# A change to a kernel

A Trainium2 kernel in Tile for eight cores. Each change is traced through the code before it is run; then its result is given, and at the end why.

## The inputs

From the reference program:

~~~python
D_MODEL = 1024
BATCH = 1
SEQ = 512
DEPTH = 1
SSD_EXPAND = 2
SSD_D_INNER = SSD_EXPAND * D_MODEL
SSD_HEAD_DIM = 64
SSD_HEADS = SSD_D_INNER // SSD_HEAD_DIM
SSD_GROUPS = 4
SSD_HEADS_PER_GROUP = SSD_HEADS // SSD_GROUPS
SSD_STATE = 128
SSD_CONV = 4
SSD_CHUNK = 128
SSD_BC = SSD_GROUPS * SSD_STATE
SSD_XBC = SSD_D_INNER + 2 * SSD_BC
SSD_IN = SSD_D_INNER + SSD_XBC + SSD_HEADS
SGU_WIDTH = D_MODEL
SGU_GROUPS = 8
SGU_GROUP_DIM = SGU_WIDTH // SGU_GROUPS
SGU_CHUNK = 128
SGU_IN = 2 * SGU_WIDTH
N_BRANCH = 2
GATE_IN = N_BRANCH * D_MODEL
IN_COLS = SSD_IN + SGU_IN + GATE_IN
MIX_WIDTH = SSD_D_INNER + SGU_WIDTH
D_FF = 2816
FFN_CONV = 3
NORM_EPS = 1e-6
LN_EPS = 1e-5
kernel_name = "hybrid_ssd_sgu_convffn_block"
~~~

The reference program's inputs, by name, type and shape, before any split over the cores:

~~~text
x: bfloat16 [1, 512, 1024]
norm1_w: bfloat16 [1, 1024]
w_in: bfloat16 [1, 1024, 9248]
b_gate: bfloat16 [1, 2048]
conv_a_w: bfloat16 [1, 4, 3072]
conv_a_b: bfloat16 [1, 3072]
dt_bias: bfloat16 [1, 32]
a_log: bfloat16 [1, 32]
d_skip: bfloat16 [1, 32]
ssd_norm_w: bfloat16 [1, 2048]
uv_b: bfloat16 [1, 2048]
v_ln_w: bfloat16 [1, 1024]
v_ln_b: bfloat16 [1, 1024]
w_spatial: bfloat16 [1, 8, 128, 128]
b_spatial: bfloat16 [1, 8, 128]
w_branch: bfloat16 [1, 3072, 1024]
w_out: bfloat16 [1, 1024, 1024]
norm2_w: bfloat16 [1, 1024]
w_up: bfloat16 [1, 1024, 5632]
conv_f_w: bfloat16 [1, 3, 5632]
conv_f_b: bfloat16 [1, 5632]
w_down: bfloat16 [1, 2816, 1024]
final_norm_w: bfloat16 [1024]
~~~

## The kernel

This version passes the check below.

~~~python
from concourse import mybir, bass
import concourse.tile as tile
from concourse.replica_groups import PhysicalAddress, get_dma_mask_from_physical, logical_to_physical_core_id
F32 = mybir.dt.float32
BF = mybir.dt.bfloat16
AF = mybir.ActivationFunctionType
OP = mybir.AluOpType
RG = [list(range(8))]
AX = mybir.AxisListType
def input_shard_spec():
    ax = ("core_a", "core_b", "hbm")
    return {"x": (None, ax, None), "w_down": (None, ax, None), "w_spatial": (None, ax, None, None), "b_spatial": (None, ax, None)}
def kernel(tc, ins, outs):
    nc = tc.nc
    V, S, G, T, SY = nc.vector, nc.scalar, nc.gpsimd, nc.tensor, nc.sync
    ps_pid = SY.partition_id()
    pg_pid = G.partition_id()
    why = "partition ids are below 8"
    bc_ofs = nc.s_assert_within((ps_pid & 1) * 512 + (ps_pid >> 1) * 128, 0, 896, skip_runtime_bounds_check_because=why)
    gs_g = nc.s_assert_within(pg_pid >> 1, 0, 3, skip_runtime_bounds_check_because=why)
    with tc.sbuf_pool(name="sb", bufs=1) as sb, tc.psum_pool(name="ps", bufs=1) as ps:
        def st(name, shape, dt=BF, tag=None):
            return sb.tile(shape, dt, name=name, tag=tag or name)
        def pt(tag, shape, dt=F32, bufs=1):
            return ps.tile(shape, dt, name=tag, tag=tag, bufs=bufs)
        acc = lambda: pt("acc", [128, 512], F32, 6)
        tpf = lambda: pt("tp", [128, 512], F32, 2)
        tpb = lambda: pt("tp", [128, 1024], BF, 2)
        DEP = mybir.DependencyInfo(mybir.DependencyClass.Sync, mybir.DependencyReason.DATA)
        p, pp = ps_pid, pg_pid
        ET = mybir.EngineType
        with tc.manual_schedule(engines={ET.PE, ET.Activation, ET.DVE, ET.SP, ET.Pool}):
            xs64 = st("xs64", [64, 1024])
            SY.dma_start(xs64[:], ins["x"][0])
            rowsA = st("rowsA", [8, 128])
            win = ins["w_in"][0].rearrange("(k p) c -> p k c", p=128)
            wia = st("wia", [128, 3, 8, 256], tag="tW")
            wbc = st("wbc", [128, 8, 128])
            wx, wz, wg = [wia[:, i] for i in range(3)]
            wv = st("wv", [128, 8, 128])
            wdt = st("wdt", [128, 8, 4])
            wb = st("wb", [128, 24, 1024])
            wbr = ins["w_branch"][0].rearrange("(k p) c -> p k c", p=128)
            for i in range(2):
                (SY, S)[i].dma_start(wb[:, i, :], wbr[:, i, :])
            S.preload_act_table_set("natural_log_exp_and_others")
            SY.dma_start(rowsA[:], ins["norm1_w"][0].rearrange("(k p) -> k p", p=128))
            SY.dma_start(wx, win[:, :, bass.ds(p * 256 + 2048, 256)])
            SY.dma_start(wdt[:], win[:, :, bass.ds(p * 4 + 5120, 4)])
            rowV = st("rowV", [1, 3, 128])
            SY.dma_start(rowV[:, 0], ins["uv_b"][0][bass.ds(p * 128 + 1024, 128)].unsqueeze(0))
            SY.dma_start(rowV[:, 1], ins["v_ln_w"][0][bass.ds(p * 128, 128)].unsqueeze(0))
            SY.dma_start(rowV[:, 2], ins["v_ln_b"][0][bass.ds(p * 128, 128)].unsqueeze(0))
            dtb = st("dtb", [128, 4])
            SY.dma_start(dtb[:], ins["dt_bias"][0][bass.ds(p * 4, 4)].partition_broadcast(128))
            hb = st("hb", [128, 8])
            SY.dma_start(hb[:, 0:4], ins["a_log"][0][bass.ds(p * 4, 4)].partition_broadcast(128))
            cwx = st("cwx", [5, 384])
            cw, cb = ins["conv_a_w"][0], ins["conv_a_b"][0]
            SY.dma_start(cwx[0:4, 0:256], cw[:, bass.ds(p * 256, 256)])
            SY.dma_start(cwx[0:4, 256:384], cw[:, bass.ds(bc_ofs + 2048, 128)])
            rowsB = st("rowsB", [3, 128])
            wz0 = st("wz0", [128, 512])
            V.memset(wz0[:], 0.0)
            ident = st("ident", [128, 128])
            G.memset(ident[:], 0.0)
            G.affine_select(out=ident[:], in_=ident[:], compare_op=OP.not_equal, fill=1.0, base=0,
                            pattern=[[-1, 128]], channel_multiplier=1)
            epsn = st("epsn", [128, 2], F32)
            G.memset(epsn[:, 0:1], 1e-6)
            G.memset(epsn[:, 1:2], 1e-5)
            one1 = st("one1", [128, 1], F32)
            G.memset(one1[:], 1.0)
            nhalf = st("nhalf", [128, 4], F32)
            G.memset(nhalf[:], -0.5)
            ones = st("ones", [128, 128])
            G.memset(ones[:], 1.0)
            triU = st("triU", [128, 128])
            G.memset(triU[:], 1.0)
            G.affine_select(out=triU[:], in_=triU[:], compare_op=OP.is_ge, fill=0.0, base=0,
                            pattern=[[1, 128]], channel_multiplier=-1)
            triS = st("triS", [128, 128])
            G.memset(triS[:], 1.0)
            G.affine_select(out=triS[:], in_=triS[:], compare_op=OP.is_gt, fill=0.0, base=0,
                            pattern=[[-1, 128]], channel_multiplier=1)
            triL = st("triL", [128, 128])
            G.memset(triL[:], 1.0)
            G.affine_select(out=triL[:], in_=triL[:], compare_op=OP.is_ge, fill=0.0, base=0,
                            pattern=[[-1, 128]], channel_multiplier=1)
            xpad = st("xpad", [128, 3, 515])
            G.memset(xpad[:, :, 0:3], 0.0)
            wd = st("wd", [128, 3, 1024])
            G.memset(wd[0:32, 2, :], 0.0)
            acb = lambda: pt("acc", [128, 1024], BF, 6)
            def warm(n, w=None):
                w = w or tpf()
                for _ in range(n):
                    T.matmul(w[:], lhsT=wz0[:, 0:128], rhs=wz0[:], start=True, stop=True)
            def rsqrt(out, in_, scale, eps):
                S.activation(out, in_, AF.Ln, scale=scale, bias=eps)
                S.activation(out, out, AF.Exp, scale=-0.5)
            warm(8)
            junk = st("junk", [128, 1024])
            ss1 = st("ss1", [64, 3], F32)
            S.activation(junk[0:64, 0:512], xs64[:, 0:512], AF.Square, accum_out=ss1[:, 0:1])
            V.scalar_tensor_tensor(junk[0:64, 512:1024], xs64[:, 512:1024], 1.0, xs64[:, 512:1024], op0=OP.mult, op1=OP.mult,
                                   accum_out=ss1[:, 1:2])
            V.tensor_scalar(ss1[:, 1:2], ss1[:, 1:2], 1.0 / 1024, 1e-6, op0=OP.mult, op1=OP.add)
            rsqrt(ss1[:, 2:3], ss1[:, 0:1], 1.0 / 1024, ss1[:, 1:2])
            dr = st("dr", [64, 64])
            V.tensor_scalar(dr[:], ident[0:64, 0:64], ss1[:, 2:3], None, op0=OP.mult)
            ca_ps = tpb()
            T.transpose(ca_ps[:, 0:8], rowsA[:], ident[0:8, 0:8])
            cA = st("cA", [128, 8], F32)
            V.tensor_copy(cA[:], ca_ps[:, 0:8])
            xt_ps = [tpf(), acc()]
            for k in range(8):
                T.matmul(xt_ps[k > 1][:, k * 64:(k + 1) * 64], lhsT=xs64[:, k * 128:(k + 1) * 128], rhs=dr[:], start=True, stop=True)
            n1 = [st("n1%d" % h, [128, 2, 64]) for h in range(4)]
            n1a = [st("n1a%d" % h, [128, 2, 8, 64]) for h in range(4)]
            for h in range(4):
                i_ = xt_ps[h > 0][:, h * 128:(h + 1) * 128].rearrange("p (k t) -> p k t", k=2)
                n1_last = V.tensor_tensor(n1[h][:], i_, cA[:, 2 * h:2 * h + 2].unsqueeze(2).to_broadcast([128, 2, 64]), op=OP.mult)
            x2_ps = tpb()
            for k in range(8):
                T.transpose(x2_ps[:, k * 64:(k + 1) * 64], xs64[:, k * 128:(k + 1) * 128], ident[0:64, 0:64])
            xT2 = st("xT2", [128, 512])
            S.activation(xT2[:], x2_ps[:, 0:512], AF.Copy, scale=2.0)
            def ag(cc, dst, src, recv):
                fd = dst[:] if len(dst.shape) == 3 else dst[:].rearrange("p r k t -> p r (k t)")
                fs_ = src[:] if len(src.shape) == 2 else src[:].rearrange("p k t -> p (k t)")
                return cc.remote_dma_broadcast_einops(fd, fs_, remote_sem=recv, repeat="R p f -> S p R f")
            with tc.collective(replica_groups=RG, shared_outs=[t[:] for t in n1a], sems=4) as cc:
                ii = [cc.remote_dma_broadcast_einops(n1a[h][:], n1[h][:], remote_sem=cc.sems[h], repeat="R p k f -> S p k R f") for h in range(4)]
                for h in range(4):
                    cc.wait_inc(cc.sems[h], ii[h], acquire=[n1a[h][:]])
            d = SY.dma_start(wbc[:], win[:, :, bass.ds(bc_ofs + 4096, 128)])
            tc.add_manual_dep(d.ins, n1_last.ins.name, DEP, reason="the exchange goes first")
            SY.dma_start(cwx[4:5, 0:256], cb[bass.ds(p * 256, 256)].unsqueeze(0))
            SY.dma_start(cwx[4:5, 256:384], cb[bass.ds(bc_ofs + 2048, 128)].unsqueeze(0))
            SY.dma_start(rowsB[0:1, :], ins["uv_b"][0][bass.ds(p * 128, 128)].unsqueeze(0))
            SY.dma_start(rowsB[1:3, :], ins["b_gate"][0][bass.ds(p * 256, 256)].rearrange("(k p) -> k p", p=128))
            SY.dma_start(wz, win[:, :, bass.ds(p * 256, 256)])
            SY.dma_start(wv[:, :, 0:128], win[:, :, bass.ds(p * 128 + 6176, 128)])
            wu = st("wu", [128, 8, 128])
            SY.dma_start(wu[:], win[:, :, bass.ds(p * 128 + 5152, 128)])
            SY.dma_start(hb[:, 4:8], ins["d_skip"][0][bass.ds(p * 4, 4)].partition_broadcast(128))
            wsp = st("wsp", [128, 128])
            SY.dma_start(wsp[:], ins["w_spatial"][0, 0])
            bsp = st("bsp", [1, 128])
            SY.dma_start(bsp[:], ins["b_spatial"][0])
            SY.dma_start(wg, win[:, :, bass.ds(p * 256 + 7200, 256)])
            wo = st("wo", [128, 8, 1024], tag="tO")
            wor = ins["w_out"][0].rearrange("(k p) c -> p k c", p=128)
            TO = [0, 128, 224]
            wup = st("wup", [128, 2, 8, 352], tag="tW")
            wupr = ins["w_up"][0].rearrange("(k p) c -> p k c", p=128)
            wdr = ins["w_down"][0]
            chain = []
            def late(out, in_, after=None):
                d = SY.dma_start(out, in_)
                if len(chain) >= 4:
                    tc.add_manual_dep(d.ins, chain[-4].ins.name, DEP, reason="few weight pieces in flight")
                if after is not None:
                    tc.add_manual_dep(d.ins, after.ins.name, DEP, reason="the exchange goes first")
                chain.append(d)
            rowsL = st("rowsL", [24, 128])
            fwb = st("fwb", [128, 128])
            cfx = st("cfx", [4, 2, 352])
            for i in range(2, 6):
                late(wb[:, i, :], wbr[:, i, :])
            SY.dma_start(rowsL[0:8, :], ins["norm2_w"][0].rearrange("(k p) -> k p", p=128))
            SY.dma_start(rowsL[8:24, :], ins["ssd_norm_w"][0].rearrange("(k p) -> k p", p=128))
            SY.dma_start(cfx[0:3], ins["conv_f_w"][0].rearrange("t (b f) -> t b f", b=2)[:, :, bass.ds(p * 352, 352)])
            SY.dma_start(cfx[3:4], ins["conv_f_b"][0].rearrange("(b f) -> b f", b=2)[:, bass.ds(p * 352, 352)].unsqueeze(0))
            for i in range(6, 24):
                late(wb[:, i, :], wbr[:, i, :])
            for i in range(3):
                late(wo[:, i, :], wor[:, i, :])
            warm(5)
            rv = st("rv", [128, 3, 128])
            vbb, lnw, lnb = [rv[:, i] for i in range(3)]
            cX = st("cX", [128, 3, 8], F32)
            cB = st("cB", [128, 3], F32)
            hp = st("hp", [128, 4], F32)
            S.activation(hp[:], hb[:, 0:4], AF.Exp)
            def column(a, w, o, ks):
                for k in ks:
                    T.matmul(a[:].rearrange("p (r t) -> p r t", r=8), lhsT=w[:, k, o:o + 128], rhs=n1a[k // 2][:, k % 2],
                             start=(k == 0), stop=(k == 7))
            def proj(w, o):
                a = acc()
                column(a, w, o, range(8))
                return a
            tok = lambda k, c: n1a[k // 2][:, k % 2, 2 * c:2 * c + 2].rearrange("p r t -> p (r t)")
            xa = [acc(), acc()]
            pdt = tpf()
            for f in range(4):
                if f == 3:
                    for c in range(4):
                        for k in range(8):
                            T.matmul(pdt[:, 4 * c:4 * c + 4], lhsT=tok(k, c), rhs=wdt[:, k, :], start=(k == 0), stop=(k == 7))
                for j in range(2):
                    column(xa[j], wx, 128 * j, (2 * f, 2 * f + 1))
                if f == 0:
                    rv_ps = acc()
                    T.matmul(rv_ps[:, 0:384], lhsT=ones[0:1, :], rhs=rowV[:].rearrange("p a b -> p (a b)"), start=True, stop=True)
                    S.copy(rv[:].rearrange("p a b -> p (a b)"), rv_ps[:, 0:384])
            cx_ps = tpb()
            for j in range(3):
                T.transpose(cx_ps[:, 8 * j:8 * j + 5], cwx[:, j * 128:(j + 1) * 128], ident[0:5, 0:5])
            T.transpose(cx_ps[:, 64:67], rowsB[:], ident[0:3, 0:3])
            c4 = lambda a: a[:].rearrange("p (c h) -> p c h", c=4)
            dtv = st("dtv", [128, 16], F32)
            dtf = c4(dtv)
            V.tensor_tensor(dtf, pdt[:, 0:16].rearrange("p (c h) -> p c h", c=4), dtb[:].unsqueeze(1).to_broadcast([128, 4, 4]), op=OP.add)
            t0 = st("t0", [128, 16], F32)
            dt = st("dt", [128, 16], F32)
            V.scalar_tensor_tensor(c4(t0), dtf, -1.0, dtf, op0=OP.mult, op1=OP.max)
            S.activation(t0[:], t0[:], AF.Exp, scale=-1.0)
            S.activation(t0[:], t0[:], AF.Ln, bias=one1[:])
            V.tensor_copy(cX[:, :, 0:5], cx_ps[:, 0:24].rearrange("p (j t) -> p j t", j=3)[:, :, 0:5])
            for j in range(2):
                S.copy(xpad[:, j, 3:515], xa[j][:])
            V.tensor_copy(cB[:, 0:1], cx_ps[:, 64:65])
            V.tensor_scalar(cB[:, 1:3], cx_ps[:, 65:67], 0.5, None, op0=OP.mult)
            V.scalar_tensor_tensor(c4(dt), dtf, 0.0, c4(t0), op0=OP.max, op1=OP.add)
            adt = st("adt", [128, 16])
            V.scalar_tensor_tensor(c4(adt), c4(dt), -1.0, hp[:].unsqueeze(1).to_broadcast([128, 4, 4]), op0=OP.mult, op1=OP.mult)
            adtf = st("adtf", [128, 16], F32)
            V.tensor_copy(adtf[:], adt[:])
            Rr = st("Rr", [128, 16, 128], tag="tR")
            E = st("E", [128, 4, 4, 128], tag="tE")
            ea = st("ea", [128, 3, 4, 128], tag="tea")
            for i in range(16):
                if i < 8:
                    V.tensor_scalar(Rr[:, i, :], triU[:], adtf[:, i:i + 1], None, op0=OP.mult)
            for i in range(12, 16):
                G.tensor_scalar(Rr[:, i, :], triU[:], adtf[:, i:i + 1], None, op0=OP.mult)
            dg = st("dg", [128, 4, 128], tag="tD")
            for i in range(4):
                G.tensor_scalar(dg[:, i, :], ident[:], cX[:, 2, i:i + 1], None, op0=OP.mult)
            for i in range(8, 12):
                S.activation(Rr[:, i, :], triU[:], AF.Copy, scale=adtf[:, i:i + 1])
            wspm = st("wspm", [128, 128])
            G.tensor_tensor(wspm[:], wsp[:], triL[:], op=OP.mult)
            dcol = st("dcol", [128, 2], F32)
            hp4 = hb[:, 4:8].rearrange("p (j h) -> p j h", h=2)
            G.tensor_copy(dcol[0:64, :], hp4[0:64, :, 0])
            G.tensor_copy(dcol[64:128, :], hp4[64:128, :, 1])
            dD = st("dD", [128, 2, 128])
            for j in range(2):
                G.tensor_scalar(dD[:, j, :], ident[:], dcol[:, j:j + 1], None, op0=OP.mult)
            cvt = []
            def dconv(j):
                t = sb.tile([128, 512], F32, name="cva", tag="cva", bufs=3)
                V.tensor_scalar(t[:], xpad[:, j, 3:515], cX[:, j, 3:4], cX[:, j, 4:5], op0=OP.mult, op1=OP.add)
                for i in range(3):
                    V.scalar_tensor_tensor(t[:], xpad[:, j, i:i + 512], cX[:, j, i:i + 1], t[:], op0=OP.mult, op1=OP.add)
                cvt.append(t)
            bca = proj(wbc, 0)
            S.copy(xpad[:, 2, 3:515], bca[:])
            pac = tpf()
            T.matmul(pac[:, 0:16], lhsT=triS[:], rhs=adt[:], start=True, stop=True)
            T.matmul(pac[:, 16:32], lhsT=ones[:], rhs=adt[:], start=True, stop=True)
            dex = st("dex", [128, 32], F32)
            S.activation(dex[:], pac[:, 0:32], AF.Exp)
            RR = lambda c: Rr[:, 4 * c:4 * c + 4, :].rearrange("p a b -> p (a b)")
            def decay(c, l, o):
                a = acc()
                T.matmul(a[:], lhsT=l[:], rhs=RR(c), start=True, stop=True)
                S.activation(o.rearrange("p a b -> p (a b)"), a[:], AF.Exp)
            sz = st("sz", [128, 2, 512])
            za = {}
            def zproj(j, ks):
                if ks[0] == 0:
                    za[j] = acc()
                column(za[j], wz, 128 * j, ks)
            for c in range(3):
                decay(c, triS, E[:, c])
                if c:
                    decay(c, ones, ea[:, c - 1])
            decay(3, triS, E[:, 3])
            decay(3, ones, ea[:, 2])
            zproj(0, range(8))
            dconv(0)
            dconv(1)
            fs = st("fs", [128, 6, 4], F32)
            et = lambda c: dex[:, 16 + 4 * c:20 + 4 * c]
            for c, o in ((0, 0), (1, 3), (2, 5)):
                V.tensor_tensor(fs[:, o], dt[:, 4 * c:4 * c + 4], dex[:, 4 * c:4 * c + 4], op=OP.mult)
            V.tensor_tensor(fs[:, 1], fs[:, 0], et(1), op=OP.mult)
            V.tensor_tensor(fs[:, 2], fs[:, 1], et(2), op=OP.mult)
            V.tensor_tensor(fs[:, 4], fs[:, 3], et(2), op=OP.mult)
            S.preload_act_table_set("silu_and_others")
            u = st("u", [128, 512])
            xbc = st("xbc", [128, 2, 512])
            bcm = st("bcm", [128, 512])
            bcx = st("bcx", [128, 2, 512])
            vall = st("vall", [128, 8, 8], F32)
            rc0 = st("rc0", [128, 8, 2, 64])
            rc1 = st("rc1", [128, 8, 64])
            rc2 = [st("rc2%d" % j, [128, 8, 64]) for j in range(2)]
            with tc.collective(replica_groups=RG, shared_outs=[bcx[:], vall[:], rc0[:], rc1[:], rc2[0][:], rc2[1][:]], sems=6) as cc:
                a = acc()
                for i in range(4):
                    T.matmul(a[:], lhsT=dg[:, i, :], rhs=xpad[:, 2, i:i + 512], start=(i == 0), stop=(i == 3))
                for j in range(2):
                    S.activation(xbc[:, j, :], cvt[j][:], AF.Silu)
                S.activation(bcm[:], a[:], AF.Silu, bias=cX[:, 2, 4:5])
                for arm in tc.SwitchCoreId([ET.Pool], n=128):
                    rank = arm.logical % 8
                    at = lambda r: PhysicalAddress.from_phys(logical_to_physical_core_id(arm.logical - rank + r))
                    r = rank ^ 1
                    cc.remote_dma(bcx[:, rank % 2, :], bcm[:], remote_sem=cc.sems[5], pid=at(r).pnc, routing_id=at(r).rid,
                                  dma_engine_mask=get_dma_mask_from_physical(at(rank).phys, at(r).phys))
                    G.tensor_copy(bcx[:, rank % 2, :], bcm[:])
                    cc.wait_inc(cc.sems[5], bin(get_dma_mask_from_physical(at(r).phys, at(rank).phys)).count("1"), acquire=[bcx[:]])
                vt = st("vt", [128, 4, 128], F32, tag="vt")
                pv = acc()
                def vproj(cs):
                    for c in cs:
                        for k in range(8):
                            T.matmul(pv[:, 128 * c:128 * c + 128], lhsT=tok(k, c), rhs=wv[:, k, :], start=(k == 0), stop=(k == 7))
                vproj((0, 1))
                S.activation(sz[:, 0, :], za[0][:], AF.Silu)
                xps = tpb()
                for j in range(2):
                    for c in range(4):
                        T.transpose(xps[:, (2 * c + j) * 128:(2 * c + j + 1) * 128], xbc[:, j, c * 128:(c + 1) * 128], ident[:])
                    vproj((2 + j,))
                xdt = st("xdt", [128, 16, 64], tag="xdt")
                xdc = st("xdc", [128, 6, 4, 64])
                x4 = xps[:].rearrange("p (c h q) -> p c h q", c=4, q=64)
                for c, o, n in ((0, 0, 3), (1, 3, 2), (2, 5, 1)):
                    for e in range(n):
                        V.tensor_tensor(xdc[:, o + e], x4[:, c], fs[:, o + e].unsqueeze(2).to_broadcast([128, 4, 64]), op=OP.mult)
                V.tensor_tensor(xdt[:], xps[:].rearrange("p (i q) -> p i q", q=64), dt[:].unsqueeze(2).to_broadcast([128, 16, 64]), op=OP.mult)
                zproj(1, range(6))
                bps = tpb()
                for c in range(3):
                    T.transpose(bps[:, c * 128:(c + 1) * 128], bcx[:, 0, c * 128:(c + 1) * 128], ident[:])
                btk = st("btk", [128, 384])
                S.copy(btk[:], bps[:, 0:384])
                zproj(1, (6, 7))
                pcb = acc()
                for c in range(4):
                    T.matmul(pcb[:, c * 128:(c + 1) * 128], lhsT=bcx[:, 0, c * 128:(c + 1) * 128],
                             rhs=bcx[:, 1, c * 128:(c + 1) * 128], start=True, stop=True)
                S.activation(sz[:, 1, :], za[1][:], AF.Silu)
                Sb = st("Sb", [128, 3, 256])
                for z in range(3):
                    pst = acc()
                    for c in range(z + 1):
                        T.matmul(pst[:, 0:256], lhsT=btk[:, c * 128:(c + 1) * 128],
                                 rhs=xdc[:, (0, 3, 5)[c] + z - c].rearrange("p a b -> p (a b)"), start=(c == 0), stop=(c == z))
                    S.copy(Sb[:, z, :], pst[:, 0:256])
                S.preload_act_table_set("gelu_apprx_tanh_and_others")
                cbm = st("cbm", [128, 4, 128])
                V.tensor_tensor(cbm[:], pcb[:].rearrange("p (c l) -> p c l", c=4),
                                triU[:].unsqueeze(1).to_broadcast([128, 4, 128]), op=OP.mult)
                Ce = st("Ce", [128, 3, 4, 128], tag="tce")
                for c in range(1, 4):
                    G.tensor_tensor(Ce[:, c - 1], ea[:, c - 1],
                                    bcx[:, 1, c * 128:(c + 1) * 128].unsqueeze(1).to_broadcast([128, 4, 128]), op=OP.mult)
                M = st("M", [128, 4, 4, 128], tag="tM")
                for c in range(4):
                    V.tensor_tensor(M[:, c], E[:, c], cbm[:, c, :].unsqueeze(1).to_broadcast([128, 4, 128]), op=OP.mult)
                V.tensor_tensor(vt[:], pv[:].rearrange("p (c d) -> p c d", c=4), vbb.unsqueeze(1).to_broadcast([128, 4, 128]), op=OP.add)
                cl_ps = acb()
                T.transpose(cl_ps[:, 0:24], rowsL[:], ident[0:24, 0:24])
                cL = st("cL", [128, 24], F32)
                S.copy(cL[:], cl_ps[:, 0:24])
                vg = st("vg", [128, 4, 128])
                vst = st("vst", [128, 2, 4], F32)
                for c in range(4):
                    S.activation(vg[:, c, :], vt[:, c, :], AF.Gelu_apprx_tanh, accum_out=vst[:, 0, c:c + 1])
                for c in range(4):
                    V.scalar_tensor_tensor(junk[:, 0:128], vg[:, c, :], 1.0, vg[:, c, :], op0=OP.mult, op1=OP.mult,
                                           accum_out=vst[:, 1, c:c + 1])
                ua = proj(wu, 0)
                S.activation(u[:], ua[:], AF.Gelu_apprx_tanh, bias=cB[:, 0:1])
                wps = acb()
                T.transpose(wps[:, 0:128], wspm[:], ident[:])
                snd0 = st("snd0", [128, 8, 2, 64])
                snd1 = st("snd1", [128, 8, 64])
                snd2 = [st("snd2%d" % j, [128, 8, 64]) for j in range(2)]
                def gate(j):
                    a = proj(wg, 128 * j)
                    S.activation(snd0[:, :, j, :], a[:].rearrange("p (s t) -> p s t", s=8), AF.Tanh, scale=0.5, bias=cB[:, 1 + j:2 + j])
                def a2a(cc, dst, src, recv):
                    fl = lambda t: t if len(t.shape) == 3 else t.rearrange("p r a t -> p r (a t)")
                    return cc.remote_dma_broadcast_einops(fl(dst[:]), fl(src[:]), remote_sem=recv, rearrange="R p S f -> S p R f")
                def ssd_y(j):
                    py = acc()
                    T.matmul(py[:], lhsT=dD[:, j, :], rhs=xbc[:, j, :], start=True, stop=False, skip_group_check=True)
                    for hh in range(2):
                        for c in range(4):
                            h = 2 * j + hh
                            o = py[hh * 64:hh * 64 + 64, c * 128:(c + 1) * 128]
                            T.matmul(o, lhsT=xdt[:, 4 * c + h, :], rhs=M[:, c, h, :], start=False, stop=(c == 0), skip_group_check=True)
                            if c > 0:
                                T.matmul(o, lhsT=Sb[:, c - 1, h * 64:(h + 1) * 64], rhs=Ce[:, c - 1, h, :], start=False, stop=True,
                                         skip_group_check=True)
                    V.tensor_tensor(snd2[j][:], py[:].rearrange("p (s t) -> p s t", s=8),
                                    sz[:, j, :].rearrange("p (s t) -> p s t", s=8), op=OP.mult)
                ssd_y(0)
                inc = cc.remote_dma_broadcast_einops(vall[:], vst[:].rearrange("p a b -> p (a b)"), remote_sem=cc.sems[4],
                                                     repeat="R p f -> S p R f")
                i2 = a2a(cc, rc2[0], snd2[0], cc.sems[2])
                ssd_y(1)
                i3 = a2a(cc, rc2[1], snd2[1], cc.sems[3])
                cc.wait_inc(cc.sems[4], inc, acquire=[vall[:]])
                vs = st("vs", [128, 8], F32)
                V.tensor_reduce(vs[:], vall[:].rearrange("p s j -> p j s"), axis=AX.X, op=OP.add)
                V.tensor_scalar(vs[:], vs[:], 1.0 / 1024, None, op0=OP.mult)
                var = st("var", [128, 4], F32)
                V.tensor_tensor(var[:], vs[:, 0:4], vs[:, 0:4], op=OP.mult)
                V.tensor_tensor(var[:], vs[:, 4:8], var[:], op=OP.subtract)
                V.tensor_scalar(var[:], var[:], 0.0, 1e-5, op0=OP.max, op1=OP.add)
                rst = st("rst", [128, 4], F32)
                G.tensor_tensor(rst[:], var[:], nhalf[:], op=OP.pow)
                wcT = st("wcT", [128, 128])
                V.tensor_copy(wcT[:], wps[:, 0:128])
                pa, ph = [acc(), acc()], [acc(), acc()]
                cLy = cL[:, 8:24].rearrange("p (r j) -> p j r", j=2)
                yw = [st("yw%d" % j, [128, 8, 64]) for j in range(2)]
                sq = [st("sq%d" % j, [128, 8, 64]) for j in range(2)]
                def weigh(j):
                    cc.wait_inc(cc.sems[2 + j], (i2, i3)[j], acquire=[rc2[j][:]])
                    V.tensor_tensor(yw[j][:], rc2[j][:], cLy[:, j].unsqueeze(2).to_broadcast([128, 8, 64]), op=OP.mult)
                    S.activation(sq[j][:], rc2[j][:], AF.Square)
                def branch_a(ms):
                    for m in ms:
                        for j in range(2):
                            for k in range(8):
                                T.matmul(pa[m // 4][:, (m % 4) * 64:(m % 4 + 1) * 64], lhsT=wb[:, 2 * k + j, m * 128:(m + 1) * 128],
                                         rhs=yw[j][:, k, :], start=(j == 0 and k == 0), stop=(j == 1 and k == 7))
                weigh(0)
                weigh(1)
                sqs = st("sqs", [128, 8, 64])
                G.tensor_tensor(sqs[:], sq[0][:], sq[1][:], op=OP.add)
                vn = st("vn", [128, 4, 128])
                for c in range(4):
                    V.tensor_scalar(vn[:, c, :], vg[:, c, :], vs[:, c:c + 1], rst[:, c:c + 1], op0=OP.subtract, op1=OP.mult)
                V.tensor_tensor(vn[:], vn[:], lnw.unsqueeze(1).to_broadcast([128, 4, 128]), op=OP.mult)
                V.tensor_tensor(vn[:], vn[:], lnb.unsqueeze(1).to_broadcast([128, 4, 128]), op=OP.add)
                gate(0)
                gate(1)
                S.preload_act_table_set("natural_log_exp_and_others")
                i0 = a2a(cc, rc0, snd0, cc.sems[0])
                branch_a(range(4))
                pm = acc()
                T.matmul(pm[:], lhsT=ones[0:1, :], rhs=bsp[:].unsqueeze(1).to_broadcast([1, 4, 128]), start=True, stop=False, skip_group_check=True)
                for c in range(4):
                    T.matmul(pm[:, c * 128:(c + 1) * 128], lhsT=vn[:, c, :], rhs=wcT[:], start=False, stop=True, skip_group_check=True)
                yb_last = V.tensor_tensor(snd1[:], pm[:].rearrange("p (s t) -> p s t", s=8), u[:].rearrange("p (s t) -> p s t", s=8), op=OP.mult)
                i1 = a2a(cc, rc1, snd1, cc.sems[1])
                for i in range(3, 8):
                    late(wo[:, i, :], wor[:, i, :], yb_last)
                psq = tpf()
                for k in range(8):
                    T.matmul(psq[:, 0:64], lhsT=ones[:], rhs=sqs[:, k, :], start=(k == 0), stop=(k == 7))
                branch_a(range(4, 8))
                for d, r, i in ((rc0, 0, i0), (rc1, 1, i1)):
                    cc.wait_inc(cc.sems[r], i, acquire=[d[:]])
                for h in range(2):
                    T.matmul(ph[h][:, 0:256], lhsT=ident[:], rhs=xT2[:, 256 * h:256 * h + 256], start=True, stop=False, skip_group_check=True)
                pb = [acc(), acc()]
                for m in range(8):
                    for k in range(8):
                        T.matmul(pb[m // 4][:, (m % 4) * 64:(m % 4 + 1) * 64], lhsT=wb[:, 16 + k, m * 128:(m + 1) * 128], rhs=rc1[:, k, :],
                                 start=(k == 0), stop=(k == 7))
            for h in range(2):
                for k in (0, 4):
                    late(wup[:, h, k:k + 4, 0:256], wupr[:, k:k + 4, bass.ds(p * 352 + 2816 * h, 256)])
            ra = st("ra", [128, 64], F32)
            rsqrt(ra[:], psq[:, 0:64], 1.0 / 2048, epsn[:, 0:1])
            ga = st("ga", [128, 8, 64], F32, tag="xw2")
            V.scalar_tensor_tensor(ga[:], rc0[:, 0:4].rearrange("p r j t -> p (r j) t"), 1.0, ra[:].unsqueeze(1).to_broadcast([128, 8, 64]),
                                   op0=OP.add, op1=OP.mult)
            ta = st("ta", [128, 2, 256], F32, tag="wu")
            tb = st("tb", [128, 2, 256], F32, tag="vt")
            mT = st("mT", [128, 8, 64])
            for h in range(2):
                V.tensor_tensor(ta[:, h], ga[:, 4 * h:4 * h + 4].rearrange("p k t -> p (k t)"), pa[h][:, 0:256], op=OP.mult)
            for h in range(2):
                V.scalar_tensor_tensor(tb[:, h], rc0[:, 4 + 2 * h:6 + 2 * h].rearrange("p r j t -> p (r j t)"), 1.0, pb[h][:, 0:256],
                                       op0=OP.add, op1=OP.mult)
                V.tensor_tensor(mT[:, 4 * h:4 * h + 4].rearrange("p k t -> p (k t)"), ta[:, h], tb[:, h], op=OP.add)
                for ks in ((4 * h, 4 * h + 1), (4 * h + 2,), (4 * h + 3,)):
                    for m in range(8):
                        for k in ks:
                            T.matmul(ph[m // 4][:, (m % 4) * 64:(m % 4 + 1) * 64], lhsT=wo[:, k, m * 128:(m + 1) * 128], rhs=mT[:, k, :],
                                     start=False, stop=(k == 7), skip_group_check=True)
            hT = st("hT", [128, 8, 64])
            hx = st("hx", [128, 8, 64])
            hw = st("hw", [128, 8, 64], F32, tag="tea")
            n2 = [st("n2%d" % h, [128, 2, 64]) for h in range(4)]
            pq = tpf()
            qn = st("qn", [128, 8, 64])
            for h in range(2):
                S.activation(qn[:, 4 * h:4 * h + 4].rearrange("p k t -> p (k t)"), ph[h][:, 0:256], AF.Square, scale=0.5)
                V.scalar_tensor_tensor(hw[:, 4 * h:4 * h + 4], ph[h][:, 0:256].rearrange("p (k t) -> p k t", k=4), 0.5,
                                       cL[:, 4 * h:4 * h + 4].unsqueeze(2).to_broadcast([128, 4, 64]), op0=OP.mult, op1=OP.mult)
                for k in range(4 * h, 4 * h + 4):
                    T.matmul(pq[:, 0:64], lhsT=ones[:], rhs=qn[:, k, :], start=(k == 0), stop=(k == 7))
            r2 = st("r2", [128, 64], F32)
            rsqrt(r2[:], pq[:, 0:64], 1.0 / 1024, epsn[:, 0:1])
            S.preload_act_table_set("silu_and_others")
            n2a = [st("n2a%d" % h, [128, 8, 2, 64], tag=("xdt", "xdc", "tR", "tD")[h]) for h in range(4)]
            for h in range(4):
                V.tensor_tensor(n2[h][:], hw[:, 2 * h:2 * h + 2], r2[:].unsqueeze(1).to_broadcast([128, 2, 64]), op=OP.mult)
            for h in range(2):
                V.tensor_scalar(hT[:, 4 * h:4 * h + 4].rearrange("p k t -> p (k t)"), ph[h][:, 0:256], 0.5, None, op0=OP.mult)
            with tc.collective(replica_groups=RG, shared_outs=[t[:] for t in n2a + [hx]], sems=5) as cc:
                ii = [ag(cc, n2a[h], n2[h], cc.sems[h]) for h in range(4)]
                i4 = a2a(cc, hx, hT, cc.sems[4])
                for h in range(4):
                    cc.wait_inc(cc.sems[h], ii[h], acquire=[n2a[h][:]])
                cc.wait_inc(cc.sems[4], i4, acquire=[hx[:]])
            cf_ps = acb()
            for i in range(6):
                T.transpose(cf_ps[:, 4 * i:4 * i + 4], cfx[:, i // 3, TO[i % 3]:TO[i % 3] + 128], ident[0:4, 0:4])
            cF = st("cF", [128, 6, 4], F32)
            S.copy(cF[:], cf_ps[:, 0:24].rearrange("p (i t) -> p i t", i=6))
            warm(9)
            sa = st("sa", [128, 3, 512], tag="tE")
            act = st("act", [128, 3, 512], tag="tM")
            fa, fm = {}, {}
            def up(i, f):
                j, h = i // 2, i % 2
                if f == 0:
                    fa[i] = acc()
                for k in range(2 * f, 2 * f + 2):
                    fm[i, f] = T.matmul(fa[i][:].rearrange("p (r t) -> p r t", r=8), lhsT=wup[:, h, k, TO[j]:TO[j] + 128], rhs=n2a[f][:, :, k % 2, :],
                             start=(k == 0), stop=(k == 7))
            ft = {}
            posts = []
            def post(i):
                j, h = i // 2, i % 2
                a, f = fa[i], 3 * h + j
                t = ft[i] = sb.tile([128, 512], F32, name="cva", tag="cva", bufs=3)[:]
                S.activation(t, a[:], AF.Identity, scale=cF[:, f, 2:3], bias=cF[:, f, 3:4])
                V.scalar_tensor_tensor(t[:, 1:512], a[:, 0:511], cF[:, f, 1:2], t[:, 1:512], op0=OP.mult, op1=OP.add)
                posts.append(V.scalar_tensor_tensor(t[:, 2:512], a[:, 0:510], cF[:, f, 0:1], t[:, 2:512], op0=OP.mult, op1=OP.add))
            def glu(j):
                S.activation(sa[:, j, :], ft[2 * j], AF.Silu)
                (V if j == 2 else G).tensor_tensor(act[:, j, :], ft[2 * j + 1], sa[:, j, :], op=OP.mult)
            for f in range(4):
                for i in range(2):
                    up(i, f)
            for h in range(2):
                late(wup[:, h, :, 256:352], wupr[:, :, bass.ds(p * 352 + 2816 * h + 256, 96)], fm[0, 3])
            late(wd[:, 0:2, :], wdr[0:256, :].rearrange("(k p) c -> p k c", p=128), fm[0, 3])
            late(wd[32:128, 2, :], wdr[256:352, :], fm[0, 3])
            SY.dma_start(fwb[:], ins["final_norm_w"][bass.ds(p * 128, 128)].partition_broadcast(128))
            for i in range(2):
                post(i)
            glu(0)
            for i in range(2, 6):
                for f in range(4):
                    up(i, f)
                post(i)
                if i % 2:
                    glu(i // 2)
            dsa = st("dsa", [128, 4, 8, 128])
            drc = [st("drc%d" % q, [128, 8, 128], tag=("xpad", "bcx", "sz", "junk")[q]) for q in range(4)]
            fin = [st("fin%d" % q, [128, 129]) for q in range(4)]
            da = {}
            def down(q, ks):
                for e in range(2):
                    if ks[0] == 0:
                        da[q, e] = acc()
                    for k in ks:
                        T.matmul(da[q, e][:], lhsT=act[:, k, q * 128:(q + 1) * 128], rhs=wd[:, k, e * 512:(e + 1) * 512],
                                 start=(k == 0), stop=(k == 2))
                    if ks[-1] == 2:
                        o = dsa[:, q, 4 * e:4 * e + 4].rearrange("p s d -> p (s d)")
                        if q == 3 and e:
                            S.copy(o[:, 0:256], da[q, e][:, 0:256])
                            V.tensor_copy(o[:, 256:512], da[q, e][:, 256:512])
                        elif e:
                            V.tensor_copy(o, da[q, e][:])
                        else:
                            S.copy(o, da[q, e][:])
            def total(q):
                pf = tpf()
                T.matmul(pf[:, 0:128], lhsT=hx[:, 2 * q:2 * q + 2].rearrange("p s t -> p (s t)"), rhs=ident[:], start=True, stop=False)
                for r in range(8):
                    T.matmul(pf[:, 0:128], lhsT=ident[:], rhs=drc[q][:, r, :], start=False, stop=(r == 7))
                V.tensor_tensor(fin[q][:, 0:128], pf[:, 0:128], fwb[:], op=OP.mult)
                with nc.allow_low_precision(reason="rounded once, summed in fp32"):
                    S.activation(junk2[:], pf[:, 0:128], AF.Square, accum_out=fin[q][:, 128:129])
            junk2 = st("junk2", [128, 128])
            oall = [st("oall%d" % q, [128, 8, 129]) for q in range(4)]
            so = st("so", [128, 4], F32)
            og = st("og", [128, 4, 1024], tag="tO")
            def norm(q):
                r = so[:, q:q + 1]
                V.tensor_reduce(r, oall[q][:, :, 128:129].rearrange("p r o -> p (r o)"), axis=AX.X, op=OP.add)
                S.activation(r, r, AF.Ln, scale=1.0 / 1024, bias=epsn[:, 0:1])
            def root(q):
                S.activation(so[:, q:q + 1], so[:, q:q + 1], AF.Exp, scale=-0.5)
            def store(q):
                r = so[:, q:q + 1]
                V.tensor_scalar(og[:, q].rearrange("p (r d) -> p r d", r=8), oall[q][:, :, 0:128], r, None, op0=OP.mult)
                SY.dma_start(outs[0][0][q * 128:(q + 1) * 128, :], og[:, q])
            with tc.collective(replica_groups=RG, shared_outs=[t[:] for t in drc + oall], sems=8) as cc:
                for q in range(3):
                    down(q, (0, 1))
                S.preload_act_table_set("natural_log_exp_and_others")
                ii = []
                for q in range(4):
                    down(q, (2,) if q < 3 else (0, 1, 2))
                    ii.append(a2a(cc, drc[q], dsa[:, q], cc.sems[q]))
                jj = []
                for q in range(4):
                    cc.wait_inc(cc.sems[q], ii[q], acquire=[drc[q][:]])
                    total(q)
                    jj.append(ag(cc, oall[q], fin[q], cc.sems[4 + q]))
                    if q == 2:
                        cc.wait_inc(cc.sems[4], jj[0], acquire=[oall[0][:]])
                        norm(0)
                        root(0)
                for q in range(1, 4):
                    cc.wait_inc(cc.sems[4 + q], jj[q], acquire=[oall[q][:]])
            for q in range(4):
                if q:
                    root(q)
                if q < 3:
                    norm(q + 1)
                store(q)
~~~

## The check

Each version is built for the chip and then run in the instruction-level simulator with its race detector on. The run must end, and the outputs must be finite and agree with the reference within bounds. A version can fail by a data race, a semaphore race, a deadlock, NaN or inf, wrong values, a read of memory that it has not written, or a refusal by the build. The simulator fills memory that was never written with NaN and refuses most reads of bytes that still belong to an earlier tile. Tile gives a tile its slot at its first write; tiles of one tag take their slots in the order in which the code first writes them, while other ready work may be reordered; a deadlock over slots is found when the kernel is built.

## Change 1, to the kernel above

~~~diff
--- before.py
+++ after.py
@@ -46,7 +46,6 @@
             S.preload_act_table_set("natural_log_exp_and_others")
             SY.dma_start(rowsA[:], ins["norm1_w"][0].rearrange("(k p) -> k p", p=128))
             SY.dma_start(wx, win[:, :, bass.ds(p * 256 + 2048, 256)])
-            SY.dma_start(wdt[:], win[:, :, bass.ds(p * 4 + 5120, 4)])
             rowV = st("rowV", [1, 3, 128])
             SY.dma_start(rowV[:, 0], ins["uv_b"][0][bass.ds(p * 128 + 1024, 128)].unsqueeze(0))
             SY.dma_start(rowV[:, 1], ins["v_ln_w"][0][bass.ds(p * 128, 128)].unsqueeze(0))
@@ -58,6 +57,7 @@
             cwx = st("cwx", [5, 384])
             cw, cb = ins["conv_a_w"][0], ins["conv_a_b"][0]
             SY.dma_start(cwx[0:4, 0:256], cw[:, bass.ds(p * 256, 256)])
+            SY.dma_start(wdt[:], win[:, :, bass.ds(p * 4 + 5120, 4)])
             SY.dma_start(cwx[0:4, 256:384], cw[:, bass.ds(bc_ofs + 2048, 128)])
             rowsB = st("rowsB", [3, 128])
             wz0 = st("wz0", [128, 512])
@@ -471,9 +471,11 @@
                     for k in range(8):
                         T.matmul(pb[m // 4][:, (m % 4) * 64:(m % 4 + 1) * 64], lhsT=wb[:, 16 + k, m * 128:(m + 1) * 128], rhs=rc1[:, k, :],
                                  start=(k == 0), stop=(k == 7))
-            for h in range(2):
-                for k in (0, 4):
-                    late(wup[:, h, k:k + 4, 0:256], wupr[:, k:k + 4, bass.ds(p * 352 + 2816 * h, 256)])
+            def late_up(f, after=None):
+                for h in range(2):
+                    late(wup[:, h, 2 * f:2 * f + 2, 0:256], wupr[:, 2 * f:2 * f + 2, bass.ds(p * 352 + 2816 * h, 256)], after)
+            late_up(0)
+            late_up(1)
             ra = st("ra", [128, 64], F32)
             rsqrt(ra[:], psq[:, 0:64], 1.0 / 2048, epsn[:, 0:1])
             ga = st("ga", [128, 8, 64], F32, tag="xw2")
@@ -495,36 +497,44 @@
                                      start=False, stop=(k == 7), skip_group_check=True)
             hT = st("hT", [128, 8, 64])
             hx = st("hx", [128, 8, 64])
-            hw = st("hw", [128, 8, 64], F32, tag="tea")
             n2 = [st("n2%d" % h, [128, 2, 64]) for h in range(4)]
+            n2a = [st("n2a%d" % h, [128, 8, 2, 64], tag=("xdt", "xdc", "tR", "tD")[h]) for h in range(4)]
+            r2a = st("r2a", [128, 8, 64], F32)
             pq = tpf()
             qn = st("qn", [128, 8, 64])
-            for h in range(2):
-                S.activation(qn[:, 4 * h:4 * h + 4].rearrange("p k t -> p (k t)"), ph[h][:, 0:256], AF.Square, scale=0.5)
-                V.scalar_tensor_tensor(hw[:, 4 * h:4 * h + 4], ph[h][:, 0:256].rearrange("p (k t) -> p k t", k=4), 0.5,
-                                       cL[:, 4 * h:4 * h + 4].unsqueeze(2).to_broadcast([128, 4, 64]), op0=OP.mult, op1=OP.mult)
+            hq = lambda t, h: t[:, 4 * h:4 * h + 4].rearrange("p k t -> p (k t)")
+            def n2_part(f):
+                return V.scalar_tensor_tensor(n2[f][:], ph[f // 2][:, (f % 2) * 128:(f % 2 + 1) * 128].rearrange("p (k t) -> p k t", k=2), 0.5,
+                                              cL[:, 2 * f:2 * f + 2].unsqueeze(2).to_broadcast([128, 2, 64]), op0=OP.mult, op1=OP.mult)
+            def h_square(h):
+                S.activation(hq(qn, h), ph[h][:, 0:256], AF.Square, scale=0.5)
                 for k in range(4 * h, 4 * h + 4):
                     T.matmul(pq[:, 0:64], lhsT=ones[:], rhs=qn[:, k, :], start=(k == 0), stop=(k == 7))
+            n2_part(0)
+            n2_part(1)
+            h_square(0)
+            n2_part(2)
+            n2_last = n2_part(3)
+            V.tensor_scalar(hq(hT, 0), ph[0][:, 0:256], 0.5, None, op0=OP.mult)
+            h_square(1)
+            V.tensor_scalar(hq(hT, 1), ph[1][:, 0:256], 0.5, None, op0=OP.mult)
+            late_up(2, n2_last)
+            late_up(3, n2_last)
             r2 = st("r2", [128, 64], F32)
             rsqrt(r2[:], pq[:, 0:64], 1.0 / 1024, epsn[:, 0:1])
             S.preload_act_table_set("silu_and_others")
-            n2a = [st("n2a%d" % h, [128, 8, 2, 64], tag=("xdt", "xdc", "tR", "tD")[h]) for h in range(4)]
-            for h in range(4):
-                V.tensor_tensor(n2[h][:], hw[:, 2 * h:2 * h + 2], r2[:].unsqueeze(1).to_broadcast([128, 2, 64]), op=OP.mult)
-            for h in range(2):
-                V.tensor_scalar(hT[:, 4 * h:4 * h + 4].rearrange("p k t -> p (k t)"), ph[h][:, 0:256], 0.5, None, op0=OP.mult)
-            with tc.collective(replica_groups=RG, shared_outs=[t[:] for t in n2a + [hx]], sems=5) as cc:
+            with tc.collective(replica_groups=RG, shared_outs=[t[:] for t in n2a + [r2a, hx]], sems=6) as cc:
                 ii = [ag(cc, n2a[h], n2[h], cc.sems[h]) for h in range(4)]
-                i4 = a2a(cc, hx, hT, cc.sems[4])
-                for h in range(4):
-                    cc.wait_inc(cc.sems[h], ii[h], acquire=[n2a[h][:]])
-                cc.wait_inc(cc.sems[4], i4, acquire=[hx[:]])
+                ii.append(ag(cc, r2a, r2, cc.sems[4]))
+                ii.append(a2a(cc, hx, hT, cc.sems[5]))
+                for d, r in zip(n2a + [r2a, hx], range(6)):
+                    cc.wait_inc(cc.sems[r], ii[r], acquire=[d[:]])
             cf_ps = acb()
             for i in range(6):
                 T.transpose(cf_ps[:, 4 * i:4 * i + 4], cfx[:, i // 3, TO[i % 3]:TO[i % 3] + 128], ident[0:4, 0:4])
             cF = st("cF", [128, 6, 4], F32)
             S.copy(cF[:], cf_ps[:, 0:24].rearrange("p (i t) -> p i t", i=6))
-            warm(9)
+            warm(4)
             sa = st("sa", [128, 3, 512], tag="tE")
             act = st("act", [128, 3, 512], tag="tM")
             fa, fm = {}, {}
@@ -536,19 +546,25 @@
                     fm[i, f] = T.matmul(fa[i][:].rearrange("p (r t) -> p r t", r=8), lhsT=wup[:, h, k, TO[j]:TO[j] + 128], rhs=n2a[f][:, :, k % 2, :],
                              start=(k == 0), stop=(k == 7))
             ft = {}
-            posts = []
             def post(i):
                 j, h = i // 2, i % 2
                 a, f = fa[i], 3 * h + j
                 t = ft[i] = sb.tile([128, 512], F32, name="cva", tag="cva", bufs=3)[:]
-                S.activation(t, a[:], AF.Identity, scale=cF[:, f, 2:3], bias=cF[:, f, 3:4])
-                V.scalar_tensor_tensor(t[:, 1:512], a[:, 0:511], cF[:, f, 1:2], t[:, 1:512], op0=OP.mult, op1=OP.add)
-                posts.append(V.scalar_tensor_tensor(t[:, 2:512], a[:, 0:510], cF[:, f, 0:1], t[:, 2:512], op0=OP.mult, op1=OP.add))
+                n = sb.tile([128, 512], BF, name="cvs", tag="cvs", bufs=3)[:]
+                V.tensor_tensor(n, a[:], r2a[:].rearrange("p r t -> p (r t)"), op=OP.mult)
+                S.activation(t, n, AF.Identity, scale=cF[:, f, 2:3], bias=cF[:, f, 3:4])
+                if i < 5:
+                    t1 = sb.tile([128, 512], BF, name="cvt", tag="cvt", bufs=2)[:]
+                    S.activation(t1, n, AF.Copy, scale=cF[:, f, 1:2])
+                    G.tensor_tensor(t[:, 1:512], t[:, 1:512], t1[:, 0:511], op=OP.add)
+                else:
+                    V.scalar_tensor_tensor(t[:, 1:512], n[:, 0:511], cF[:, f, 1:2], t[:, 1:512], op0=OP.mult, op1=OP.add)
+                V.scalar_tensor_tensor(t[:, 2:512], n[:, 0:510], cF[:, f, 0:1], t[:, 2:512], op0=OP.mult, op1=OP.add)
             def glu(j):
                 S.activation(sa[:, j, :], ft[2 * j], AF.Silu)
                 (V if j == 2 else G).tensor_tensor(act[:, j, :], ft[2 * j + 1], sa[:, j, :], op=OP.mult)
-            for f in range(4):
-                for i in range(2):
+            for f, n in enumerate((4, 3, 2, 2)):
+                for i in range(n):
                     up(i, f)
             for h in range(2):
                 late(wup[:, h, :, 256:352], wupr[:, :, bass.ds(p * 352 + 2816 * h + 256, 96)], fm[0, 3])
@@ -559,7 +575,7 @@
                 post(i)
             glu(0)
             for i in range(2, 6):
-                for f in range(4):
+                for f in range((0, 0, 2, 1, 0, 0)[i], 4):
                     up(i, f)
                 post(i)
                 if i % 2:
@@ -622,12 +638,10 @@
                     if q == 2:
                         cc.wait_inc(cc.sems[4], jj[0], acquire=[oall[0][:]])
                         norm(0)
-                        root(0)
                 for q in range(1, 4):
                     cc.wait_inc(cc.sems[4 + q], jj[q], acquire=[oall[q][:]])
             for q in range(4):
-                if q:
-                    root(q)
+                root(q)
                 if q < 3:
                     norm(q + 1)
                 store(q)
~~~

### Trace

1. The hunks in order.
   - The `wdt` load moves behind the first `cwx` load on the SP queue.
   - `wup` is loaded by `late_up(f)`, in k-pairs instead of halves.
   - `hw` goes. `n2` is now the unscaled h times norm weight, and a new `r2a` [128, 8, 64] F32 is gathered. The collective has 6 semaphores.
   - `warm(9)` becomes `warm(4)`.
   - `post` gains tags `cvs` (3 slots) and `cvt` (2 slots), multiplies by `r2a`, and moves one tap to ScalarE and GpSimd.
   - The `up` order becomes (4, 3, 2, 2), and the later loop starts at f = 2, 1, 0, 0.
   - `root(0)` moves out of the last collective.

2. The `wdt` move. The only reader is `rhs=wdt[:, k, :]` for `pdt`, much later in the code. The writer keeps its name and slice, so Tile's dependency on that read still covers it.

3. `late_up` coverage. Each call writes `wup[:, h, 2 * f:2 * f + 2, 0:256]` for h = 0, 1. Calls 0 to 3 write k = 0..7, all eight rows, columns 0:256. `up(i, f)` reads k = 2f, 2f+1 at columns `TO[j]:TO[j] + 128`. For i = 0..3, j is 0 or 1, so the columns are 0:128 and 128:256, all inside the early pieces. i = 4, 5 read 224:352, whose upper part 256:352 arrives with the loads after `fm[0, 3]`. These are issued before `up(4, 0)` in the code. Every byte has a writer ahead of its reader.

4. Can the new waits of `late_up(2, n2_last)` form a cycle? `n2_last` is a VectorE read of `ph[1]`, which needs `wo` pieces 0..7, all queued earlier on SP. The chain wait goes to the fourth piece back, also earlier. `fm[0, 3]` needs f = 3 pieces, queued before the loads that wait for it. All edges point backward.

5. Trips of `up`. f = 0 runs i = 0..3, f = 1 runs i = 0..2, f = 2 and f = 3 run i = 0, 1. Then `(0, 0, 2, 1, 0, 0)[i]` gives i = 2 the range 2, 3 and i = 3 the range 1, 2, 3, while i = 4 and 5 take all four. Each i gets f = 0..3 once, `fa[i]` is made at f = 0, and start and stop fall on k = 0 and k = 7. No group is cut or doubled.

6. PSUM slots. Tag `acc` has 6 banks. Before the `up` loops they are held by `pa`, `pb` and `ph`. All are read by the ta/tb products, the squares, `n2_part` and `hT`, none of which needs a later matmul into `acc`. `cf_ps` and `fa[0..3]` take five. i = 4 and 5 reuse banks released by `cf_ps` and by `fa[0]`, whose only reader is now one VectorE multiply. Each group has its own bank, so the `first_mm` clearing described in the Trainium skill's PSUM page does not touch another group.

7. Reads of `ph` by ScalarE and VectorE together: could they collide in a bank? `h_square(0)` and `n2_part` both read `ph[0]`. The tile is one tensor, and Tile orders same-bank pairs of two engines within a tensor. `n2_part(2)` reads `ph[1]`, another bank. This closes.

8. The new exchange. `r2` is 2-D and `r2a` 3-D, so `ag` uses both directly with "R p f -> S p R f", f = 64, like `fin` into `oall`. Semaphores: `n2a` 0..3, `r2a` 4, `hx` 5. The zip order matches `ii`, with `sems=6`, so no semaphore serves two sends. `acquire` names each destination. `n2a` keeps its tags, whose earlier tiles are all consumed in phase one.

9. The arithmetic. Previously n2 = 0.5·ph·w·r2. Now the matmul uses 0.5·ph·w and `post` multiplies by r2. r2 varies only by token and is the same on every partition, because the `ones` product fills all rows, so it commutes with the contraction. Column order is (r t) on both sides. The multiply precedes the shifted taps, so neighbouring tokens use their own r2. The bf16 intermediates `n` and `t1` only add small rounding.

10. `post` by hand. i = 0: VectorE writes `n`; ScalarE writes `t` whole and `t1` whole; GpSimd adds `t1[:, 0:511]` into `t[:, 1:512]`; VectorE adds the last tap into `t[:, 2:512]`. All GpSimd operands are SBUF, as the PSUM page demands. Only VectorE touches `a`, with one PSUM input. i = 5 takes both shifted taps on VectorE.
   Slots: `cva` trip 3 reuses trip 0's, freed by the Silu earlier on ScalarE. Trip 4 reuses trip 1's, freed by GpSimd's `glu(0)`, which precedes add2 there. `cvt` trip 2 waits for add0. `cvs` trip 3 waits for trip 0's last tap. No loop of waits.

11. `root`. The loop now runs `root(0)` before `norm(1)` and `store(0)`. `norm(0)` wrote `so[:, 0:1]` earlier, so each root still runs once, before its store.

12. Space, since growth is `cvs` 3072, `cvt` 2048, `r2a` 2048 = 7168 bytes. Dropping `hw` frees nothing, as `ea` keeps `tea` at 3072. The tags of the old kernel, per partition:
   - up to `wo`: 112832 (`wb` 49152, `wo` 16384, `tW` 12288, `n1a` 8192 and others);
   - through `cva`: 136224;
   - through `M`: 167680;
   - through `sqs` and `vn`: 180448;
   - through `cF`: 188224;
   - with `dsa`, `fin`, `junk2`, `oall`, `so`: 206176.

   These figures round each tile to 32 bytes. The new total is 213344, against about 212992 in the Trainium skill's SBUF page (224 KiB less 16 KiB). Unrounded, small tiles give back 434 bytes, and the total is 212910.

13. So the space is on the edge: 82 bytes under unrounded, 352 over rounded. The skill gives its usable figure only as approximate, so the printed lines do not settle it. It remains the one real danger.

14. Weighing. Order, waits, coverage, banks and arithmetic all close. The riskiest new access is the VectorE read of `r2a` in `post`, closed by the `wait_inc` on `cc.sems[4]` with `acquire=[d[:]]`. The competing outcome is a build refusal for space. A pass is somewhat more likely, because the slot counts of the new tags are small and nothing else fails.

Verdict before the run: it passes the check (chance of passing: 62 in 100).

### Result

The version was refused by the build.

~~~text
ValueError: Not enough space for pool "sb" with 208.34375 kb per partition, max_allocated=0 in MemoryType.SB. There was 207.8740234375 kb per partition left
Pool allocated at kernel.py:26
~~~

## Trying a fix

Steps 12 and 13 found it: the message's 208.34375 kb is the rounded 213344 bytes, against 207.8740234375 kb left, about 481 bytes short. The new `r2a` takes 2048; it can take tag `tea`, which `hw` left and whose `ea` is last read for `Ce`.

~~~diff
--- before.py
+++ after.py
@@ -500,5 +500,5 @@
             n2 = [st("n2%d" % h, [128, 2, 64]) for h in range(4)]
             n2a = [st("n2a%d" % h, [128, 8, 2, 64], tag=("xdt", "xdc", "tR", "tD")[h]) for h in range(4)]
-            r2a = st("r2a", [128, 8, 64], F32)
+            r2a = st("r2a", [128, 8, 64], F32, tag="tea")
             pq = tpf()
             qn = st("qn", [128, 8, 64])
~~~

Tag `tea` stays at 3072 bytes, since `ea` is larger than `r2a`, so the pool falls to 211296 bytes, 206.34375 kb, below the limit. The new risk is that peers write `r2a` over a live `ea`; its only readers are the `Ce` products of the earlier collective, and `n2a` is placed in reused tags the same way. A second fault in the longer `post` or the new exchange, hidden by the refusal, remains possible. Chance of passing: 86 in 100.

The patched version passed the check.

The run confirms that moving `r2a` alone makes the pool fit and that nothing behind the refusal fails the check; it ran in the simulator, not on a chip. The patch cures the fault for the check and keeps the whole change. It gives up only freedom of placement: writes of `r2a` must now wait for `ea`'s last reads. Tag `wu`, also 2048 bytes, whose `ta` is last read for `mT`, is another place (not run).

## Why change 1 failed

The deciding rule is slot sharing: a tag is allocated as many slots as its `bufs`, each sized to its largest tile and padded to 32 bytes per partition, and tiles of one tag share them. The rule is Tile's; the limit comes from the message. Before the change, the pool kept 6687 bytes free because later tiles such as `hw` and `n2a` lived in the tags of earlier ones.

On a chip. The build refuses this version, so no program exists and nothing reaches a chip.

The trace in hindsight. Step 12 formed the right total, then set an unrounded 212910 beside it, and step 13 treated the two as equally open ("82 bytes under unrounded, 352 over rounded"). Tiles are padded to 32 bytes per partition, so the rounded figure is the one that counts. It already exceeded the 212992 bytes that the trace itself took from the Trainium skill's SBUF page. The small tiles give back 434 bytes, so the unrounded total is 212910. That also exceeds the 212863 bytes of the message, although that exact limit was not printed before the run.

Step 14 then argued that "the slot counts of the new tags are small". Size against the remaining room mattered, not the slot count: the change adds 7168 bytes to a nearly full pool. Its finding that nothing else fails was borne out by the patched version.

Step 6 is loose. With six `acc` slots, `cf_ps` and `fa[0..3]` take five, so i = 4 can have the sixth. Only i = 5 needs one released in that group, and it need not be that of `fa[0]`.

To carry over. When a change adds tags to a pool that is nearly full, total the padded tile sizes and let that total decide. Removing a tile whose tag still has a tenant at least as large frees nothing.
